# A change to a kernel

A Trainium2 kernel in raw Bass. Each change is traced through the code before it is run; then its result is given, and at the end why.

## The inputs

From the reference program:

~~~python
D_MODEL = 1024
BATCH = 1
SEQ = 1024
DEPTH = 1
HEAD_DIM = 64
SB_HEADS = 8
DIFF_HEADS = 4
SB_WIDTH = SB_HEADS * HEAD_DIM
DIFF_QK_WIDTH = DIFF_HEADS * 2 * HEAD_DIM
DIFF_V_WIDTH = DIFF_HEADS * 2 * HEAD_DIM
N_BRANCHES = 2
IN_WIDTH = 3 * SB_WIDTH + 2 * DIFF_QK_WIDTH + DIFF_V_WIDTH + N_BRANCHES * D_MODEL
D_FF = 4 * D_MODEL
BLOCK_Q = 128
ROPE_THETA = 10000.0
LN_EPS = 1e-5
RMS_EPS = 1e-5
DEEPNORM_ALPHA = (2.0 * DEPTH) ** 0.25
DEEPNORM_BETA = (8.0 * DEPTH) ** -0.25
kernel_name = "hybrid_stickbreak_diffattn_gated_deepnorm"
_drawn_inputs = setup_inputs
def setup_inputs(seed: int = 0) -> dict:
    key = jax.random.key(seed)
    ks = jax.random.split(key, 17)
    f32 = jnp.float32
    def dense(k, shape, fan_in, gain=1.0):
        return jax.random.normal(k, shape, f32) * (fan_in ** -0.5) * gain
    x = jax.random.normal(ks[0], (BATCH, SEQ, D_MODEL), f32)
    w_in = dense(ks[1], (DEPTH, D_MODEL, IN_WIDTH), D_MODEL)
    col_gain = np.ones((IN_WIDTH,), np.float32)
    col_gain[2 * SB_WIDTH:3 * SB_WIDTH] = DEEPNORM_BETA
    v_b_start = 3 * SB_WIDTH + 2 * DIFF_QK_WIDTH
    col_gain[v_b_start:v_b_start + DIFF_V_WIDTH] = DEEPNORM_BETA
    w_in = w_in * jnp.asarray(col_gain)
    w_branch_a = dense(ks[2], (DEPTH, SB_WIDTH, D_MODEL), SB_WIDTH, DEEPNORM_BETA)
    w_branch_b = dense(ks[3], (DEPTH, DIFF_V_WIDTH, D_MODEL), DIFF_V_WIDTH, DEEPNORM_BETA)
    w_out = dense(ks[4], (DEPTH, D_MODEL, D_MODEL), D_MODEL, DEEPNORM_BETA)
    lambda_q1 = 0.1 * jax.random.normal(ks[5], (DEPTH, HEAD_DIM), f32)
    lambda_k1 = 0.1 * jax.random.normal(ks[6], (DEPTH, HEAD_DIM), f32)
    lambda_q2 = 0.1 * jax.random.normal(ks[7], (DEPTH, HEAD_DIM), f32)
    lambda_k2 = 0.1 * jax.random.normal(ks[8], (DEPTH, HEAD_DIM), f32)
    subln_gain = 1.0 + 0.02 * jax.random.normal(ks[9], (DEPTH, 2 * HEAD_DIM), f32)
    ln1_gain = 1.0 + 0.02 * jax.random.normal(ks[10], (DEPTH, D_MODEL), f32)
    ln1_bias = 0.02 * jax.random.normal(ks[11], (DEPTH, D_MODEL), f32)
    w_ff1 = dense(ks[12], (DEPTH, D_MODEL, D_FF), D_MODEL, DEEPNORM_BETA)
    w_ff2 = dense(ks[13], (DEPTH, D_FF, D_MODEL), D_FF, DEEPNORM_BETA)
    ln2_gain = 1.0 + 0.02 * jax.random.normal(ks[14], (DEPTH, D_MODEL), f32)
    ln2_bias = 0.02 * jax.random.normal(ks[15], (DEPTH, D_MODEL), f32)
    return {"x": x, "w_in": w_in, "w_branch_a": w_branch_a, "w_branch_b": w_branch_b, "w_out": w_out,
            "lambda_q1": lambda_q1, "lambda_k1": lambda_k1, "lambda_q2": lambda_q2, "lambda_k2": lambda_k2,
            "subln_gain": subln_gain, "ln1_gain": ln1_gain, "ln1_bias": ln1_bias,
            "w_ff1": w_ff1, "w_ff2": w_ff2, "ln2_gain": ln2_gain, "ln2_bias": ln2_bias}
def setup_inputs(seed=0):
    import zlib
    import numpy as np
    out = dict(_drawn_inputs(seed))
    spreads = {}
    factors = {'lambda_q1': 200.0,
     'lambda_k1': 5.066,
     'lambda_q2': 7.383,
     'lambda_k2': 8.0,
     'subln_gain': 27.045,
     'ln1_gain': 8.082,
     'ln1_bias': 7.798,
     'ln2_gain': 23.935,
     'ln2_bias': 23.699,
     'w_branch_a': 2.901}
    for name, (base, spread) in spreads.items():
        noise = np.random.default_rng([zlib.crc32(name.encode()), seed]).standard_normal(out[name].shape)
        drawn = base * np.exp(spread * noise) if base else spread * noise
        out[name] = __import__('jax').numpy.asarray(drawn.astype(out[name].dtype))
    for name, factor in factors.items():
        out[name] = (out[name] * factor).astype(out[name].dtype)
    return out
~~~

## The kernel

This version passes the check below. Parts that the changes do not touch are left out, as marked.

~~~python
from contextlib import ExitStack
import numpy as np
import concourse.bass as bass
from concourse import mybir
F32 = mybir.dt.float32
F32R = mybir.dt.float32r
ALU = mybir.AluOpType
ACT = mybir.ActivationFunctionType
AX_X = mybir.AxisListType.X
P = 128
D = 1024
S = 1024
HD = 64
# ... lines 14 to 17 left out
SB_GROUPS = 4
GROUPS = 8
# ... lines 20 to 44 left out
class Group:
    def __init__(self, g, sb, tiles, rope):
        self.g, self.sb, self.tiles, self.rope = g, sb, tiles, rope
        self.batches = SB_BATCH if sb else DF_BATCH
        self.nunits = SB_UNITS if sb else DF_UNITS
        total = 48 * tiles
        self.head = 24 if sb else 30
        single = (sum(1 for v, _ in self.batches if v == u) == 1 for u, _ in self.batches)
        weight = np.cumsum([5 if one else 4 for one in single])
        self.until = [int(self.head + w * (total - self.head) // weight[-1]) for w in weight]
    def z(self, j):
        return self.g * 16 + j
    def unit(self, u):
        return self.g * 16 + u if self.sb else self.g * 8 + (u + 32)
    def tr(self, k):
        return self.g * 26 + k if self.sb else self.g * 14 + (k + 48)
    def tile(self, t):
        return self.g * 3 + (3 + t)
    def plain(self, t, h):
        if not self.rope:
            if isinstance(self.g, int) and self.g == GROUPS - 1:
                return 32 + 2 * t + h
            return self.g * 6 + (6 + 2 * t + h)
        return self.g * 2 + (24 - 6 + h)
    def roped(self, t, h):
        return self.g * 4 + (2 * t + h - 12)
    def is_rope(self, t):
        return self.rope and t < 2
    def halves_at(self, k):
        lo = 24 if k == 0 else self.until[k - 1]
        hi = self.until[k]
        return [i for i in range(1, 2 * self.tiles) if lo < 24 * (i + 1) <= hi]
class Chain:
    def __init__(self, eng, sem):
        self.eng, self.sem, self.base, self.n = eng, sem, 0, 0
    def __call__(self, ins):
        ins.then_inc(self.sem, 1)
        self.n += 1
    def sync(self):
        self.eng.wait_ge(self.sem, self.base + self.n)
    def link(self, ins):
        self(ins)
        self.sync()
    def loop(self, start, end, per, body):
        before = self.n
        with self.eng.Fori(start, end) as i:
            self.base, self.n = i * per + (before - start * per), 0
            body(i)
            assert self.n == per, f"the loop's body counts {self.n}, not {per}"
        self.base, self.n = 0, before + per * (end - start)
def layer_kernel(nc, x, w_in, w_branch_a, w_branch_b, w_out, lambda_q1, lambda_k1, lambda_q2,
                 lambda_k2, subln_gain, ln1_gain, ln1_bias, w_ff1, w_ff2, ln2_gain, ln2_bias,
                 consts, rope, out):
    with ExitStack() as ctx:
        base = (nc.sbuf_base + 63) // 64 * 64
        def at(name, kib, shape, dt=F32, off=0):
# ... lines 101 to 103 left out
        def sem(name):
            return ctx.enter_context(nc.semaphore(name))
# ... lines 106 to 110 left out
        q_st = [at(f"q_st{m}", 96 + 4 * m, [P, S], F32R) for m in range(2)]
        k_hi = [at(f"k_hi{m}", 104 + 4 * m, [P, S], F32R) for m in range(2)]
        k_lo = [at(f"k_lo{m}", 112 + 4 * m, [P, S], F32R) for m in range(2)]
# ... lines 114 to 117 left out
        sb_be = be + [y[:, 6, :], y[:, 7, :]]
        sb_om = om + [y[:, 4, :], y[:, 5, :]]
# ... lines 120 to 126 left out
        cs = at("cs", 156, [P, 2, S])
        w_raw = at("w_raw", 164, [P, KT, P])
        w_hi = [at(f"w_hi{s}", 168 + 8 * s, [P, KT, P], F32R) for s in range(3)]
        w_lo = [at(f"w_lo{s}", 172 + 8 * s, [P, KT, P], F32R) for s in range(3)]
        stage = [at(f"stage{t}", 192 + 4 * t, [P, S]) for t in range(3)]
        small = at("small", 204, [P, 4, P])
        ident, strict, loose, cap = (small[:, i, :] for i in range(4))
# ... lines 134 to 139 stand in the diff
        stats = [vecs[:, 160 + 12 * p:172 + 12 * p] for p in range(2)]
        aggr = [vecs[:, 184 + 2 * p:186 + 2 * p] for p in range(2)]
        ln_v, ln_s, ln_r, ln_t = ([vecs[:, 188 + 4 * i + p:189 + 4 * i + p] for p in range(2)]
                                  for i in range(4))
        lams = at("lams", 154, [P, 4, HD])
        res = at("res", 128, [P, KT, S])
        gains = at("gains", 160, [P, 2, D])
# ... lines 147 to 170 left out
        up_banks = [p_proj[:, 0, :], p_proj[:, 1, :], p_tr[:, :], p_av[:, :]]
        dn_banks = [p_z[0][:, 0:NH], p_z[0][:, NH:S], p_z[1][:, 0:NH], p_z[1][:, NH:S]]
        s_const, s_rope, s_lam = sem("s_const"), sem("s_rope"), sem("s_lam")
        s_x = [sem(f"s_x{b}") for b in range(TB)]
        s_one, s_zero = sem("s_one"), sem("s_zero")
        xt_turned, xt_hi, xt_lo = sem("xt_turned"), sem("xt_hi"), sem("xt_lo")
        lam_dots, lam_exps, lam_done = sem("lam_dots"), sem("lam_exps"), sem("lam_done")
# ... lines 178 to 186 stand in the diff
            sem("at_used"), sem("av_done"), sem("av_up"), sem("av_read"), sem("y_done"))
        sq_ready, ss_done, v_eps, v_root, rs_ready = (
            sem("sq_ready"), sem("ss_done"), sem("v_eps"), sem("v_root"), sem("rs_ready"))
        bc_done, yn_ready = sem("bc_done"), sem("yn_ready")
        ya_split, yb_hi, yb_split = sem("ya_split"), sem("yb_hi"), sem("yb_split")
        gate_ready, br_done, br_read, m_ready = (
            sem("gate_ready"), sem("br_done"), sem("br_read"), sem("m_ready"))
        s_gain1, s_gain2 = sem("s_gain1"), sem("s_gain2")
        wo_in = [sem("wo_in0"), sem("wo_in1")]
        wo_split, wo_done = sem("wo_split"), sem("wo_done")
        mt_hi, mt_lo, o_done, o_read = sem("mt_hi"), sem("mt_lo"), sem("o_done"), sem("o_read")
        row_in = [sem("row_in0"), sem("row_in1")]
        ln_var, ln_root, x1_ready, x1_kept = sem("ln_var"), sem("ln_root"), sem("x1_ready"), sem("x1_kept")
        x1_turned, x1_hi, x1_lo = sem("x1_turned"), sem("x1_hi"), sem("x1_lo")
        w1_in = [sem("w1_in0"), sem("w1_in1")]
        w2_in = [sem("w2_in0"), sem("w2_in1")]
        w1_hi, w1_lo, w2_hi, w2_lo = sem("w1_hi"), sem("w1_lo"), sem("w2_hi"), sem("w2_lo")
        up_done, up_relu, h_ready, h_hi, h_lo = (
            sem("up_done"), sem("up_relu"), sem("h_ready"), sem("h_hi"), sem("h_lo"))
        dn_done, dn_added = sem("dn_done"), sem("dn_added")
        f_ready = sem("f_ready")
        s_out = [sem("s_out0"), sem("s_out1")]
        dve_own = sem("dve_own")
# ... lines 210 to 217 left out
        LOOPED = SB_GROUPS - 1
# ... lines 219 to 224 left out
            return ap.rearrange("p (k c) -> p k c", k=n)
        def apart(eng):
            eng.wait_ge(s_one, 1)
        def wait_stage(eng, g, roped):
            if roped:
                eng.wait_ge(rp_done, g * 4 - 12)
            else:
# ... lines 232 to 239 stand in the diff
                    for i2 in range(len(G.batches))]
            if k < 2:
                if not (isinstance(g, int) and g == 0):
                    eng.wait_ge(av_done, G.unit(0))
                return
            p = k - 2
            if ends[p]:
                eng.wait_ge(av_done, G.unit(sum(ends[:p])) + 1)
            else:
                per = sum(not e for e in ends)
                before = sum(not e for e in ends[:p])
                start = g * 8 if G.sb else g * 4 + 16
                eng.wait_ge(at_used, start + (before + 1))
        block = ctx.enter_context(nc.Block())
        @block.sync
        def _(sp):
            sp.dma_start(small[:, :, :], consts.rearrange("p (i c) -> p i c", i=4)).then_inc(s_const, 16)
            sp.dma_start(y[:, 0, :], x_tok[0]).then_inc(s_x[0], 16)
            def load_tile(n, col):
                if not (isinstance(n, int) and n == 0):
                    sp.wait_ge(wt_lo, n)
                sp.dma_start(w_raw[:, :, :], w_in_v[:, :, bass.ds(col, P)]).then_inc(wt_in, 16)
            for t in range(3):
                load_tile(t, SB_W * t)
                if t == 0:
# ... lines 265 to 267 left out
                    for i, v in enumerate((lambda_q1, lambda_k1, lambda_q2, lambda_k2)):
                        sp.dma_start(lams[:, i, :], v.broadcast_to([P, HD])).then_inc(s_lam, 16)
            with sp.Fori(1, SB_GROUPS) as g:
                for t in range(3):
                    load_tile(g * 3 + t, g * P + SB_W * t)
            sp.dma_start(cs[:, :, :], rope).then_inc(s_rope, 16)
# ... lines 274 to 334 left out
        def _(pe):
            def half_matmuls(n_slot, h, last):
                o = p_proj[:, h, :]
                for k in range(KT):
                    cols = slice(h * NH, h * NH + NH)
# ... lines 340 to 347 left out
            def filler(G):
                for t in range(G.tiles):
                    n = G.tile(t)
                    for h in range(2):
                        if h == 0:
                            pe.wait_ge(wt_lo, n + 1)
                        if t == 0:
                            pe.wait_ge(pj_plain, G.g * 6 + (5 + h) if G.sb else G.g * 2 + (17 + h))
                        elif G.rope:
                            pe.wait_ge(rp_free, G.roped(t - 1, h) + 1)
# ... lines 358 to 360 left out
            def scores(g, j):
# ... lines 362 to 364 left out
                if not (isinstance(g, int) and g == 0 and j < 2):
                    pe.wait_ge(z_read, g * 16 + (j - 1))
                lhs = q_st[m][:, qb * P:(qb + 1) * P]
                for lo in range(0, width, NH):
                    w = max(min(width - lo, NH), 256)
                    pe.matmul(z[:, lo:lo + w], lhs, k_hi[m][:, lo:lo + w], start=True, stop=False)
                    mm = pe.matmul(z[:, lo:lo + w], lhs, k_lo[m][:, lo:lo + w], start=False, stop=True)
# ... lines 372 to 378 stand in the diff
                g = G.g
                fill = filler(G)
                done = [0]
                def fill_to(n):
                    while done[0] < n:
                        next(fill)
                        done[0] += 1
# ... lines 386 to 388 left out
                if G.sb:
# ... lines 390 to 392 left out
                pe.wait_ge(pj_plain, g * 6 + 6 if G.sb else g * 2 + 18)
                for vb in range(2):
                    if not (isinstance(g, int) and g == 0 and vb == 0):
                        pe.wait_ge(tr_read, G.tr(vb))
                    for i in range(4):
                        blk = 4 * vb + i
                        mm = pe.transpose(p_tr[:, i * P:(i + 1) * P], stage[2][:, blk * P:(blk + 1) * P], ident)
                    mm.then_inc(tr_done, 1)
                def turn(k):
# ... lines 402 to 408 stand in the diff
                        blk = 4 * b + i
                        w = sb_be[u % 4] if G.sb else df_e1[u % 3]
                        mm = pe.transpose(p_tr[:, i * P:(i + 1) * P], w[:, blk * P:(blk + 1) * P], ident)
                    mm.then_inc(tr_done, 1)
                def values(k):
                    u, b = G.batches[k]
                    qb = u // 2 if G.sb else u
# ... lines 416 to 418 left out
                    if b == 0 and not (isinstance(g, int) and g == 0 and u == 0):
                        pe.wait_ge(av_read, G.unit(u))
                    for i in range(n):
                        blk = 4 * b + i
                        if G.sb:
# ... lines 424 to 429 left out
                if not G.sb:
# ... lines 431 to 433 left out
                for k, (u, b) in enumerate(G.batches):
                    last_b = k + 1 == len(G.batches) or G.batches[k + 1][0] != u
# ... lines 436 to 438 left out
                    if G.sb:
                        if b == 0 and u + 3 < G.nunits:
                            scores(g, u + 3)
                    elif u + 2 < G.nunits:
# ... lines 443 to 447 left out
                if not (isinstance(g, int) and g == GROUPS - 1):
                    first_scores(g + 1)
                values(len(G.batches) - 1)
# ... lines 451 to 470 left out
            pe.wait_ge(s_zero, 4)
            first_scores(0)
            attention(Group(0, True, 3, False))
            with pe.Fori(1, SB_GROUPS - 1) as g:
                attention(Group(g, True, 3, False))
            attention(Group(SB_GROUPS - 1, True, 3, True))
            attention(Group(SB_GROUPS, False, 3, True))
            with pe.Fori(SB_GROUPS + 1, GROUPS - 1) as g:
                attention(Group(g, False, 3, True))
            attention(Group(GROUPS - 1, False, 2, False))
# ... lines 481 to 489 left out
            def branch(i, first, part):
                if part == 0:
                    pe.wait_ge(wt_lo, i * 3 + 27)
                for h in range(2):
                    if first:
                        pe.wait_ge(z_read, 128)
                    else:
                        pe.wait_ge(br_read, i * 2 + (part - 1))
# ... lines 498 to 571 left out
            def up(c, par, first=False):
                for h in range(2):
# ... lines 574 to 576 left out
                    for t in range(2):
# ... lines 578 to 584 left out
                        else:
                            o = up_banks[bank]
                            if isinstance(c, int) and c == 1:
# ... lines 588 to 590 left out
                        for k in range(KT):
                            cols = slice(h * NH, h * NH + NH)
# ... lines 593 to 596 left out
            def down(c, par):
# ... lines 598 to 600 left out
                for tb in range(TB):
                    for h in range(2):
                        n = 2 * tb + h
                        if isinstance(c, int) and c == 0 and n < 4:
# ... lines 605 to 608 left out
                        for t in range(2):
                            rws = slice(tb * P, tb * P + P)
                            cols = slice(h * NH, h * NH + NH)
# ... lines 612 to 626 left out
        def _(act):
            act.wait_ge(lam_dots, 1)
            act.activation(exps, dots, ACT.Exp).then_inc(lam_exps, 1)
            for n in range(2 * TB):
                tb, j = n // 2, n % 2
                act.wait_ge(xt_turned, n + 1)
                act.activation(xt_h[:, 4 * j:4 * j + 4, tb * P:(tb + 1) * P], by_block(x_banks[n % 8]),
                               ACT.Copy).then_inc(xt_hi, 1)
            def plain(n, h, dst, wait_dst):
                act.wait_ge(pj_done, n * 2 + (h + 1))
                wait_dst()
                act.activation(dst[:, h * NH:(h + 1) * NH], p_proj[:, h, :], ACT.Copy).then_inc(pj_plain, 1)
# ... lines 639 to 650 stand in the diff
                g = G.g
                def project_done(k):
                    for i in ([0] if k < 0 else G.halves_at(k)):
                        t, h = i // 2, i % 2
                        if G.is_rope(t):
                            act.wait_ge(pj_done, G.tile(t) * 2 + (h + 1))
                            if not (isinstance(g, int) and g == SB_GROUPS - 1 and i == 0):
                                act.wait_ge(rp_done, G.roped(t, h))
                            for qd in range(4):
                                mm = act.activation(swap[32 * qd:32 * qd + 32, :],
                                                    p_proj[32 * (qd ^ 1):32 * (qd ^ 1) + 32, h, :], ACT.Copy)
                            mm.then_inc(rp_swap, 1)
                        else:
                            def free():
                                if t == 2:
# ... lines 666 to 672 stand in the diff
                    act.wait_ge(qk_done, G.z(u) + 1)
                    if u < 4:
# ... lines 675 to 681 stand in the diff
                    qb = u // 2
                    if u >= 4:
                        last = max(k for k, x in enumerate(G.batches) if x[0] == u - 4)
                        act.wait_ge(tr_done, G.tr(last + 2) + 1)
                    act.activation(sb_be[u % 4][:, 0:(qb + 1) * P], p_z[u % 2][:, 0:(qb + 1) * P], ACT.Sigmoid,
                                   scale=SCALE).then_inc(z_read, 1)
                def exponentials(u, m):
                    act.wait_ge(pk_ready, G.z(2 * u + m) - 63)
                    if m == 0:
                        if u >= 3:
                            last = max(k for k, x in enumerate(G.batches) if x[0] == u - 3)
                            act.wait_ge(tr_done, G.tr(last + 2) + 1)
                        else:
                            act.wait_ge(tr_done, G.tr(0))
                            if u == 2:
                                act.wait_ge(av_done, G.unit(0))
# ... lines 698 to 700 left out
                def out_up(u):
                    if not G.sb:
                        apart(act)
                    act.wait_ge(av_done, G.unit(u) + 1)
                    if G.sb:
                        if not (isinstance(g, int) and g == 0 and u == 0):
                            act.wait_ge(av_read, G.unit(u))
                        act.activation(y_up[0:HD, :], p_av[HD:P, 0:256], ACT.Copy).then_inc(av_up, 1)
                    else:
                        act.activation(y[:, g, u * P:(u + 1) * P] if isinstance(g, int) else
                                       y[:, bass.ds(g, 1), u * P:(u + 1) * P].rearrange("p a c -> p (a c)"),
                                       p_av[:, 0:P], ACT.Copy).then_inc(av_read, 1)
                for u in range(3 if G.sb else 1):
                    if G.sb:
# ... lines 715 to 720 left out
                for vb in range(2):
                    act.wait_ge(tr_done, G.tr(vb) + 1)
                    if not (isinstance(g, int) and g == 0) and vb == 0:
                        act.wait_ge(av_done, G.unit(0))
                    if G.sb:
                        act.activation(v_st[:, 4 * vb:4 * vb + 4, :, 0:HD],
                                       p_tr[:, :].rearrange("p (b m d) -> p b m d", b=4, m=2),
                                       ACT.Copy).then_inc(tr_hi, 1)
                    else:
                        act.activation(v_f[:, 4 * vb:4 * vb + 4, :], by_block(p_tr[:, :]), ACT.Copy)\
                           .then_inc(tr_read, 1)
                if not G.sb:
                    exponentials(1, 0)
                    exponentials(1, 1)
                for k, (u, b) in enumerate(G.batches):
                    qb = u // 2 if G.sb else u
# ... lines 737 to 740 left out
                    if G.sb:
                        act.activation(a_t[:, k % 2, 0:n, 0, :], by_block(p_tr[:, 0:n * P], n), ACT.Copy)\
                           .then_inc(tr_hi, 1)
                    else:
                        act.activation(w_t[:, k % 2, 0:n * P], p_tr[:, 0:n * P], ACT.Copy).then_inc(tr_read, 1)
                    if b == 0 and u > 0:
                        out_up(u - 1)
                    if G.sb:
                        if b == 0 and u + 3 < G.nunits:
                            weights_om(u + 3)
                        if last_b and u + 3 < G.nunits:
                            weights_be(u + 3)
                    elif u + 2 < G.nunits:
                        if b == 0:
# ... lines 755 to 765 stand in the diff
            attention(Group(SB_GROUPS - 1, True, 3, True))
            attention(Group(SB_GROUPS, False, 3, True))
            with act.Fori(SB_GROUPS + 1, GROUPS - 1) as g:
                attention(Group(g, False, 3, True))
            attention(Group(GROUPS - 1, False, 2, False))
            act.wait_ge(av_read, 96)
            act.wait_ge(tr_done, 160)
# ... lines 773 to 776 left out
            for h in range(4):
                act.wait_ge(yn_ready, 2 * h + 2)
                act.activation(y_h[:, 4 + h, :], y[:, 4 + h, :], ACT.Copy).then_inc(yb_hi, 1)
            for t in range(2):
                act.wait_ge(pj_plain, 34 + 2 * t)
                act.activation(stage[t][:, :], stage[t][:, :], ACT.Sigmoid).then_inc(gate_ready, 1)
            def gates(i):
                for t in range(2):
                    for h in range(2):
# ... lines 786 to 788 left out
                        act.activation(stage[t][:, h * NH:(h + 1) * NH], p_proj[:, h, :], ACT.Sigmoid)\
# ... lines 790 to 792 left out
            def split_merged(tb, s, first):
# ... lines 794 to 800 left out
                act.activation(m_h[s][:, :, :], res_rows(tb), ACT.Copy).then_inc(mt_hi, 1)
# ... lines 802 to 804 left out
            def keep(tb, s):
# ... lines 806 to 808 left out
                act.activation(res_rows(tb), by_block(rows[s][:, :], 8), ACT.Copy, scale=ALPHA)\
                   .then_inc(x1_kept, 1)
                for j in range(2):
                    apart(act)
                    act.wait_ge(x1_turned, tb * 2 + (j + 1))
                    act.activation(xt_h[:, 4 * j:4 * j + 4, bass.ds(tb * P, P)], by_block(p_proj[:, j, :]),
                                   ACT.Copy).then_inc(x1_hi, 1)
# ... lines 816 to 827 left out
            def hidden(c, par, first=False, keep_last=False):
                for n in range(4):
# ... lines 830 to 838 left out
                    if not (isinstance(c, int) and c < 2) and n == 0:
                        act.wait_ge(dn_done, c * 16 - 16)
                    act.activation(h_h[par][t][:, h * NH:(h + 1) * NH], h_f[:, n % 2, :], ACT.Copy)\
# ... lines 842 to 851 left out
        def _(dve):
            own = Chain(dve, dve_own)
            def sub(o, a, b):
                return dve.tensor_tensor(o, a, b.bitcast(F32), ALU.subtract)
            dve.memset(one, 1.0).then_inc(s_one, 1)
            dve.wait_ge(s_lam, 5 * 16)
            own(dve.tensor_tensor(lams[:, 0, :], lams[:, 0, :], lams[:, 1, :], ALU.mult))
            own.link(dve.tensor_tensor(lams[:, 2, :], lams[:, 2, :], lams[:, 3, :], ALU.mult))
            dve.tensor_reduce(dots, lams[:, 0::2, :], AX_X, ALU.add).then_inc(lam_dots, 1)
            own.link(dve.tensor_scalar(g_sub, g_sub, 1.0 - LAM_INIT, None, ALU.mult))
# ... lines 862 to 864 left out
            for n in range(2 * TB):
# ... lines 866 to 868 left out
                sub(o, by_block(x_banks[n % 8]), xt_h[:, 4 * j:4 * j + 4, tb * P:(tb + 1) * P]).then_inc(xt_lo, 1)
                if n == 0:
                    split_tile(0, 16)
                if n == 8:
                    split_tile(1, 32)
            dve.wait_ge(lam_exps, 1)
            own.link(dve.tensor_scalar(n_lam, exps[:, 1:2], -LAM_INIT, None, ALU.add))
            own.link(dve.tensor_tensor(n_lam, n_lam, exps[:, 0:1], ALU.subtract))
            split_tile(2, 48)
            dve.wait_ge(pj_done, 2)
# ... lines 879 to 895 stand in the diff
                g = G.g
                def split_next(t):
                    n = G.tile(t)
                    dve.wait_ge(pj_done, n * 2 + 2)
                    last = isinstance(g, int) and g == GROUPS - 1
                    split_tile(t, n * 16 + (16 * 4 + (16 if last else 0)))
                def rope_half(t, h):
                    cols = slice(h * NH, h * NH + NH)
# ... lines 904 to 910 stand in the diff
                    dve.wait_ge(rp_sin, G.roped(t, h) + 1)
                    dve.wait_ge(rp_free, G.roped(t, h) + 1)
                    dve.tensor_tensor(stage[t][:, cols], stage[t][:, cols], swap[:, :], ALU.add)\
                       .then_inc(rp_done, 1)
                def weights(u):
# ... lines 916 to 929 stand in the diff
                    z = p_z[m]
                    dg = slice(u * P, (u + 1) * P)
                    own.link(dve.tensor_tensor(z[:, dg], z[:, dg], cap, ALU.min))
                    own.link(dve.tensor_reduce(peak[s][:, m:m + 1], z[:, 0:(u + 1) * P], AX_X, ALU.max))
                    dve.tensor_scalar(n_peak[s][:, m:m + 1], peak[s][:, m:m + 1], -SCALE, None, ALU.mult)\
                       .then_inc(pk_ready, 1)
                def combine(u):
# ... lines 937 to 939 left out
                    own.link(dve.reciprocal(e_inv[s], e_sum[s]))
                    own.link(dve.tensor_tensor(c_neg[s][:, 0:1], e_inv[s][:, 1:2], n_lam, ALU.mult))
                    e1, e2 = df_e1[u % 3], df_e2[u % 3]
                    own.link(dve.tensor_scalar(e2[:, 0:w], e2[:, 0:w], c_neg[s][:, 0:1], None, ALU.mult))
                    dve.scalar_tensor_tensor(out=e1[:, 0:w], in0=e1[:, 0:w], scalar=e_inv[s][:, 0:1],
                                             in1=e2[:, 0:w], op0=ALU.mult, op1=ALU.add).then_inc(a_ready, 1)
                def out_low(u):
                    m, qb = u % 2, u // 2
                    dve.wait_ge(av_up, G.unit(u) + 1)
                    dve.tensor_tensor(y_sum[0:HD, :], p_av[0:HD, 0:256], y_up[0:HD, :], ALU.add)\
                       .then_inc(av_read, 1)
                    dve.wait_ge(av_read, G.unit(u) + 1)
                    dst = (y[HD * m:HD * m + HD, g, qb * P:(qb + 1) * P] if isinstance(g, int) else
                           y[HD * m:HD * m + HD, bass.ds(g, 1), qb * P:(qb + 1) * P].rearrange("p a c -> p (a c)"))
                    dve.tensor_tensor(dst, y_sum[0:HD, 0:P], y_sum[0:HD, P:256], ALU.add).then_inc(y_done, 1)
                if G.sb:
                    for u in range(2):
                        weights(u)
                        product(u)
                    for vb in range(2):
                        dve.wait_ge(tr_hi, g * 26 + (vb + 1))
                        sub(v_st[:, 4 * vb:4 * vb + 4, :, HD:P],
                            p_tr[:, :].rearrange("p (b m d) -> p b m d", b=4, m=2),
                            v_st[:, 4 * vb:4 * vb + 4, :, 0:HD]).then_inc(tr_read, 1)
# ... lines 964 to 970 left out
                split_tile(2, g * 48 + (16 * 6 + (16 if isinstance(g, int) and g == GROUPS - 1 else 0)))
                if not G.sb:
                    for m in range(2):
                        peaks(1, m)
                for k, (u, b) in enumerate(G.batches):
                    qb = u // 2 if G.sb else u
                    n = min(4, qb + 1 - 4 * b)
                    last_b = 4 * b + n == qb + 1
                    if G.sb:
                        dve.wait_ge(tr_hi, g * 26 + (k + 3))
                        sub(a_t[:, k % 2, 0:n, 1, :], by_block(p_tr[:, 0:n * P], n), a_t[:, k % 2, 0:n, 0, :])\
# ... lines 982 to 984 left out
                        if b == 0 and u + 2 < G.nunits:
                            weights(u + 2)
                        if last_b and u + 2 < G.nunits:
                            product(u + 2)
                    else:
                        if b == 0 and u + 1 < G.nunits:
                            combine(u + 1)
                        if b == 0 and u + 2 < G.nunits:
# ... lines 993 to 1000 stand in the diff
                        if i in (1, 3):
# ... lines 1002 to 1010 stand in the diff
            attention(Group(GROUPS - 1, False, 2, False))
            dve.wait_ge(y_done, 64)
            dve.wait_ge(qk_done, 128)
            dve.wait_ge(av_done, 96)
            for t in range(4):
                own.link(dve.tensor_copy(y_h[:, t, :], y[:, t, :]))
                sub(y_l[:, t, :], y[:, t, :], y_h[:, t, :]).then_inc(ya_split, 1)
            dve.wait_ge(ss_done, 1)
            dve.tensor_scalar(rs_v, p_tr[:, 0:32], 1.0 / P, EPS, ALU.mult, ALU.add).then_inc(v_eps, 1)
            dve.wait_ge(v_root, 1)
            dve.wait_ge(v_eps, 1)
            own.link(dve.reciprocal(rs, rs_t))
            own.link(dve.tensor_tensor(ss, rs_v, rs, ALU.mult))
            own.link(dve.tensor_tensor(ss, ss, rs, ALU.mult))
            own.link(dve.tensor_scalar(ss, ss, -0.5, 1.5, ALU.mult, ALU.add))
            dve.tensor_tensor(rs, rs, ss, ALU.mult).then_inc(rs_ready, 1)
            for h in range(4):
                for j in range(2):
                    cols = slice(j * NH, j * NH + NH)
                    dve.wait_ge(bc_done, 2 * h + j + 1)
                    dve.wait_ge(sq_ready, h + 1)
                    dve.scalar_tensor_tensor(out=y[:, 4 + h, cols], in0=y[:, 4 + h, cols], scalar=g_sub,
                                             in1=p_proj[:, j, :], op0=ALU.mult, op1=ALU.mult)\
                        .then_inc(yn_ready, 1)
                dve.wait_ge(yb_hi, h + 1)
                sub(y_l[:, 4 + h, :], y[:, 4 + h, :], y_h[:, 4 + h, :]).then_inc(yb_split, 1)
            def merge(i, tiles, branch_next):
                for t in range(2):
                    dve.wait_ge(br_done, i * 2 + (t + 1))
                    if isinstance(i, int) and i == 0:
# ... lines 1041 to 1043 left out
                    dve.tensor_tensor(stage[t][:, :], stage[t][:, :], p_z[t][:, :], ALU.mult).then_inc(br_read, 1)
                dve.wait_ge(br_read, i * 2 + 2)
                dst = res[:, i, :] if isinstance(i, int) else \
                    res[:, bass.ds(i, 1), :].rearrange("p a c -> p (a c)")
                dve.tensor_tensor(dst, stage[0][:, :], stage[1][:, :], ALU.add).then_inc(m_ready, 1)
# ... lines 1049 to 1058 left out
            def merged_low(tb, s):
                dve.wait_ge(mt_hi, tb + 1)
                sub(m_l[s][:, :, :], res_rows(tb), m_h[s][:, :, :]).then_inc(mt_lo, 1)
            def wo_tile(k):
                dve.wait_ge(wo_in[k % 2], 16 * (k // 2 + 1))
                own.link(dve.tensor_copy(wo_h[:, k, :], wo_raw[:, k % 2, :]))
                sub(wo_l[:, k, :], wo_raw[:, k % 2, :], wo_h[:, k, :]).then_inc(wo_split, 1)
            def norm_stats(tb, s, base_n):
                for h in range(2):
                    own(dve.bn_stats(stats[s][:, 6 * h:6 * h + 6], rows[s][:, h * NH:(h + 1) * NH]))
                own.sync()
                dve.memset(ln_t[s], 0.0)
                own.link(dve.bn_aggr(aggr[s], stats[s]))
# ... lines 1072 to 1074 left out
                own.link(dve.reciprocal(ln_r[s], ln_s[s]))
                own.link(dve.tensor_tensor(ln_t[s], ln_v[s], ln_r[s], ALU.mult))
                own.link(dve.tensor_tensor(ln_t[s], ln_t[s], ln_r[s], ALU.mult))
                own.link(dve.tensor_scalar(ln_t[s], ln_t[s], -0.5, 1.5, ALU.mult, ALU.add))
                own.link(dve.tensor_tensor(ln_r[s], ln_r[s], ln_t[s], ALU.mult))
                own.link(dve.scalar_tensor_tensor(out=rows[s][:, :], in0=rows[s][:, :], scalar=aggr[s][:, 0:1],
                                                  in1=gains[:, 0, :], op0=ALU.subtract, op1=ALU.mult))
                return dve.scalar_tensor_tensor(out=rows[s][:, :], in0=rows[s][:, :], scalar=ln_r[s],
                                                in1=gains[:, 1, :], op0=ALU.mult, op1=ALU.add)
            def layer_norm1(tb, s, count):
                for h in range(2):
# ... lines 1086 to 1089 left out
                    dve.scalar_tensor_tensor(out=rows[s][:, cols], in0=rows[s][:, cols], scalar=ALPHA,
                                             in1=p_z[s][:, cols], op0=ALU.mult, op1=ALU.add).then_inc(o_read, 1)
# ... lines 1092 to 1125 left out
            def hidden(c, n, first=False):
# ... lines 1127 to 1130 left out
                dve.scalar_tensor_tensor(out=h_f[:, n % 2, :], in0=o, scalar=0.0, in1=relu[:, n % 2, :],
                                         op0=ALU.max, op1=ALU.mult).then_inc(h_ready, 1)
            def hidden_low(c, par, n):
                h, t = n // 2, n % 2
                dve.wait_ge(h_hi, c * 4 + (n + 1))
                cols = slice(h * NH, h * NH + NH)
                sub(h_l[par][t][:, cols], h_f[:, n % 2, :], h_h[par][t][:, cols]).then_inc(h_lo, 1)
# ... lines 1138 to 1179 left out
            def layer_norm2(j, first=False):
                for s in range(2):
# ... lines 1182 to 1184 left out
                    for h in range(2):
                        dve.wait_ge(dn_done, tb * 2 + (16 * (FC - 1) + h + 1))
                        cols = slice(h * NH, h * NH + NH)
# ... lines 1188 to 1192 left out
            own.loop(1, TB // 2, 18, layer_norm2)
        @block.gpsimd
        def _(pool):
            for m in range(2):
                r = slice(HD * (1 - m), HD * (1 - m) + HD)
                pool.memset(k_lo[m][r, :].bitcast(F32), 0.0).then_inc(s_zero, 2)
            pool.wait_ge(s_zero, 4)
            def tile_low(n, slot):
                pool.wait_ge(wt_hi, n + 1)
                pool.tensor_tensor(w_lo[slot][:, :, :], w_raw[:, :, :], w_hi[slot][:, :, :].bitcast(F32),
                                   ALU.subtract).then_inc(wt_lo, 1)
            def sines(G, t, h):
                pool.wait_ge(rp_swap, G.roped(t, h) + 1)
                pool.tensor_tensor(swap[:, :], swap[:, :], cs[:, 1, h * NH:(h + 1) * NH], ALU.mult)\
# ... lines 1207 to 1232 stand in the diff
            attention(Group(SB_GROUPS - 1, True, 3, True))
            attention(Group(SB_GROUPS, False, 3, True))
            with pool.Fori(SB_GROUPS + 1, GROUPS - 1) as g:
                attention(Group(g, False, 3, True))
            attention(Group(GROUPS - 1, False, 2, False))
            with pool.Fori(0, KT - 2) as i:
                tile_low(i * 3 + 29, 2)
# ... lines 1240 to 1242 left out
            def up_low(c, t):
                pool.wait_ge(w1_hi, c * 2 + (t + 1))
                pool.tensor_tensor(w1_l[t][:, :, :], w1_raw[t][:, :, :], w1_h[t][:, :, :].bitcast(F32),
                                   ALU.subtract).then_inc(w1_lo, 1)
            def down_low(c, t):
                pool.wait_ge(w2_hi, c * 2 + (t + 1))
                pool.tensor_tensor(w2_l[t][:, :], w2_raw[t][:, :], w2_h[t][:, :].bitcast(F32),
                                   ALU.subtract).then_inc(w2_lo, 1)
# ... lines 1251 to 1263 left out
def kernel(**inputs):
# ... lines 1265 to 1270 left out
    small, rope = const_arrays()
    arrays["consts"], arrays["rope"] = small, rope
# ... lines 1273 to 1278 left out
~~~

## The check

Each version is built for the chip and then run in the instruction-level simulator with its race detector on. The run must end, and the outputs must be finite and agree with the reference within bounds. A version can fail by a data race, a semaphore race, a deadlock, NaN or inf, wrong values, a read of memory that it has not written, or a refusal by the build. The simulator fills memory that was never written with NaN and refuses most reads of bytes that still belong to an earlier tile.

## Change 1, to the kernel above

~~~diff
--- before.py
+++ after.py
@@ -134,6 +134,7 @@
         vecs = at("vecs", 206, [P, 256])
         one, n_lam, g_sub = (vecs[:, i:i + 1] for i in range(3))
         dots, exps = vecs[:, 4:6], vecs[:, 6:8]
+        idle = vecs[:, 3:4]
         peak, n_peak, e_sum, e_inv, c_neg = (
             [vecs[:, 8 + 4 * i + 2 * p:10 + 4 * i + 2 * p] for p in range(2)] for i in range(5))
         ss, rs, rs_t, rs_v = (vecs[:, 32 + 32 * i:64 + 32 * i] for i in range(4))
@@ -178,9 +179,10 @@
         wt_in, wt_hi, wt_lo = sem("wt_in"), sem("wt_hi"), sem("wt_lo")
         pj_done, pj_plain = sem("pj_done"), sem("pj_plain")
         rp_swap, rp_free, rp_sin, rp_done = sem("rp_swap"), sem("rp_free"), sem("rp_sin"), sem("rp_done")
-        st_act, st_dve = sem("st_act"), sem("st_dve")
+        st_act, st_dve, st_pool = sem("st_act"), sem("st_dve"), sem("st_pool")
+        pool_idle = sem("pool_idle")
         qk_done, om_ready, z_read = sem("qk_done"), sem("om_ready"), sem("z_read")
-        be_masked = sem("be_masked")
+        be_masked, om_scanned, a_even, a_odd = sem("be_masked"), sem("om_scanned"), sem("a_even"), sem("a_odd")
         pk_ready, a_ready = sem("pk_ready"), sem("a_ready")
         tr_done, tr_hi, tr_read = sem("tr_done"), sem("tr_hi"), sem("tr_read")
         at_used, av_done, av_up, av_read, y_done = (
@@ -232,8 +234,16 @@
                 eng.wait_ge(pj_plain, g * 6 + 4)
             if not (isinstance(g, int) and g == 0):
                 eng.wait_ge(qk_done, g * 16)
-        def stacks_at(G, u, b):
-            return (u, b) == ((13, 0) if G.sb else (6, 0)) and not (isinstance(G.g, int) and G.g == GROUPS - 1)
+        def wait_weights(eng, G, u):
+            if G.sb:
+                eng.wait_ge((a_even, a_odd)[u % 2], G.g * 8 + (u // 2 + 1))
+            else:
+                eng.wait_ge(a_ready, G.g * 8 + (u + 1 - 32))
+        def stack_part(G, k):
+            if isinstance(G.g, int) and G.g == GROUPS - 1:
+                return None
+            part = k - (17 if G.sb else 8)
+            return part if 0 <= part < 3 else None
         def at_free(eng, G, k):
             g = G.g
             ends = [max(i for i, x in enumerate(G.batches) if x[0] == G.batches[i2][0]) == i2
@@ -372,7 +382,8 @@
                 mm.then_inc(qk_done, 1)
             def first_scores(g):
                 pe.wait_ge(st_act, g * 4 + 4)
-                pe.wait_ge(st_dve, g * 6 + 6)
+                pe.wait_ge(st_dve, g * 4 + 4)
+                pe.wait_ge(st_pool, g * 2 + 2)
                 scores(g, 0)
                 scores(g, 1)
             def attention(G):
@@ -402,7 +413,7 @@
                     u, b = G.batches[k]
                     qb = u // 2 if G.sb else u
                     if b == 0:
-                        pe.wait_ge(a_ready, G.unit(u) + 1)
+                        wait_weights(pe, G, u)
                     pe.wait_ge(tr_read, G.tr(k + 2))
                     n = min(4, qb + 1 - 4 * b)
                     for i in range(n):
@@ -639,12 +650,14 @@
             for t in range(3):
                 for h in range(2):
                     plain(t, h, stage[t], lambda: None)
-            def stacks(g, roped):
-                wait_stage(act, g, roped)
-                for m in range(2):
-                    r = slice(HD * m, HD * m + HD)
-                    act.activation(q_st[m][r, :], stage[0][r, :], ACT.Copy).then_inc(st_act, 1)
-                for m in range(2):
+            def stacks(g, roped, part):
+                if part == 0:
+                    wait_stage(act, g, roped)
+                    for m in range(2):
+                        r = slice(HD * m, HD * m + HD)
+                        act.activation(q_st[m][r, :], stage[0][r, :], ACT.Copy).then_inc(st_act, 1)
+                if part > 0:
+                    m = part - 1
                     r, o = slice(HD * m, HD * m + HD), slice(HD * (1 - m), HD * (1 - m) + HD)
                     act.activation(k_hi[m][o, :], stage[1][r, :], ACT.Copy).then_inc(st_act, 1)
             def attention(G):
@@ -666,7 +679,8 @@
                                     act.wait_ge(tr_done, G.tr(2))
                                 else:
                                     act.wait_ge(st_act, g * 4 + 4)
-                                    act.wait_ge(st_dve, g * 6 + 6)
+                                    act.wait_ge(st_dve, g * 4 + 4)
+                                    act.wait_ge(st_pool, g * 2 + 2)
                             plain(G.tile(t), h, stage[t], free)
                 def weights_om(u):
                     qb = u // 2
@@ -675,7 +689,7 @@
                         if not (isinstance(g, int) and g == 0) and u == 0:
                             act.wait_ge(tr_done, G.tr(0))
                     else:
-                        act.wait_ge(a_ready, G.unit(u - 4) + 1)
+                        wait_weights(act, G, u - 4)
                     act.activation(sb_om[u % 4][:, 0:(qb + 1) * P], p_z[u % 2][:, 0:(qb + 1) * P], ACT.Sigmoid,
                                    scale=-SCALE).then_inc(om_ready, 1)
                 def weights_be(u):
@@ -755,11 +769,12 @@
                             exponentials(u + 2, 0)
                         if last_b:
                             exponentials(u + 2, 1)
-                    if stacks_at(G, u, b):
-                        stacks(g + 1, G.rope)
+                    if stack_part(G, k) is not None:
+                        stacks(g + 1, G.rope, stack_part(G, k))
                     project_done(k)
                 out_up(G.nunits - 1)
-            stacks(0, False)
+            for part in range(3):
+                stacks(0, False, part)
             attention(Group(0, True, 3, False))
             with act.Fori(1, SB_GROUPS - 1) as g:
                 attention(Group(g, True, 3, False))
@@ -879,17 +894,14 @@
             split_tile(0, 64)
             dve.wait_ge(pj_done, 4)
             split_tile(1, 80)
-            def stacks(g, roped):
-                wait_stage(dve, g, roped)
-                if isinstance(g, int) and g == 0:
-                    dve.wait_ge(s_zero, 4)
+            def stacks(g, roped, part):
                 rr = [slice(HD * m, HD * m + HD) for m in range(2)]
-                for m in range(2):
-                    dve.tensor_copy(k_hi[m][rr[m], :], stage[1][rr[m], :]).then_inc(st_dve, 1)
-                for m in range(2):
-                    dve.wait_ge(st_dve, g * 6 + (m + 1))
-                    sub(k_lo[m][rr[m], :], stage[1][rr[m], :], k_hi[m][rr[m], :]).then_inc(st_dve, 1)
-                for m in range(2):
+                if part == 0:
+                    wait_stage(dve, g, roped)
+                    for m in range(2):
+                        dve.tensor_copy(k_hi[m][rr[m], :], stage[1][rr[m], :]).then_inc(st_dve, 1)
+                if part > 0:
+                    m = part - 1
                     dve.wait_ge(st_act, g * 4 + (m + 1))
                     sub(q_st[m][rr[1 - m], :], stage[0][rr[m], :], q_st[m][rr[m], :]).then_inc(st_dve, 1)
             def attention(G):
@@ -904,7 +916,8 @@
                     dve.wait_ge(rp_swap, G.roped(t, h) + 1)
                     if t == 0 and h == 0:
                         dve.wait_ge(st_act, g * 4 + 4)
-                        dve.wait_ge(st_dve, g * 6 + 6)
+                        dve.wait_ge(st_dve, g * 4 + 4)
+                        dve.wait_ge(st_pool, g * 2 + 2)
                         dve.wait_ge(s_rope, 16)
                     dve.tensor_tensor(stage[t][:, cols], p_proj[:, h, :], cs[:, 0, cols], ALU.mult)\
                        .then_inc(rp_free, 1)
@@ -916,14 +929,20 @@
                     o, w = sb_om[u % 4], u // 2 * P
                     dg = o[:, w:w + P][:, ::-1]
                     dve.wait_ge(om_ready, G.unit(u) + 1)
-                    own.link(dve.tensor_tensor_scan(dg, dg, loose[:, ::-1], 1.0, ALU.mult, ALU.max))
+                    scan = dve.tensor_tensor_scan(dg, dg, loose[:, ::-1], 1.0, ALU.mult, ALU.max)
                     if w:
+                        own.link(scan)
                         rest = o[:, 0:w][:, ::-1]
-                        own.link(dve.tensor_tensor_scan(rest, rest, rest, o[:, w:w + 1], ALU.mult, ALU.bypass))
+                        scan = dve.tensor_tensor_scan(rest, rest, rest, o[:, w:w + 1], ALU.mult, ALU.bypass)
+                    if u % 2:
+                        scan.then_inc(om_scanned, 1)
+                    else:
+                        own.link(scan)
                 def product(u):
                     o, e, w = sb_om[u % 4], sb_be[u % 4], (u // 2 + 1) * P
-                    dve.wait_ge(be_masked, G.unit(u) + 1)
-                    dve.tensor_tensor(e[:, 0:w - 1], e[:, 0:w - 1], o[:, 1:w], ALU.mult).then_inc(a_ready, 1)
+                    if u % 2 == 0:
+                        dve.wait_ge(be_masked, G.unit(u) + 1)
+                        dve.tensor_tensor(e[:, 0:w - 1], e[:, 0:w - 1], o[:, 1:w], ALU.mult).then_inc(a_even, 1)
                 def peaks(u, m):
                     s = u % 2
                     dve.wait_ge(qk_done, G.z(2 * u + m) + 1)
@@ -993,8 +1012,8 @@
                             peaks(u + 2, 0)
                         if last_b and u + 2 < G.nunits:
                             peaks(u + 2, 1)
-                    if stacks_at(G, u, b):
-                        stacks(g + 1, G.rope)
+                    if stack_part(G, k) is not None:
+                        stacks(g + 1, G.rope, stack_part(G, k))
                     for i in G.halves_at(k):
                         if G.is_rope(i // 2):
                             rope_half(i // 2, i % 2)
@@ -1002,9 +1021,10 @@
                             split_next(i // 2)
                 if G.sb:
                     out_low(G.nunits - 1)
-            stacks(0, False)
+            for part in range(3):
+                stacks(0, False, part)
             attention(Group(0, True, 3, False))
-            own.loop(1, SB_GROUPS - 1, 30, lambda g: attention(Group(g, True, 3, False)))
+            own.loop(1, SB_GROUPS - 1, 22, lambda g: attention(Group(g, True, 3, False)))
             attention(Group(SB_GROUPS - 1, True, 3, True))
             attention(Group(SB_GROUPS, False, 3, True))
             own.loop(SB_GROUPS + 1, GROUPS - 1, 56, lambda g: attention(Group(g, False, 3, True)))
@@ -1207,26 +1227,50 @@
                     .then_inc(rp_sin, 1)
             for t in range(5):
                 tile_low(t, t % 3)
+            def low_keys(g):
+                pool.memset(idle, 0.0).then_inc(pool_idle, 1)
+                pool.wait_ge(pool_idle, g + 1)
+                for m in range(2):
+                    r = slice(HD * m, HD * m + HD)
+                    if m:
+                        pool.wait_ge(st_pool, g * 2 + 1)
+                    pool.wait_ge(st_dve, g * 4 + (m + 1))
+                    pool.tensor_tensor(k_lo[m][r, :], stage[1][r, :], k_hi[m][r, :].bitcast(F32), ALU.subtract)\
+                        .then_inc(st_pool, 1)
+                pool.wait_ge(st_pool, g * 2 + 2)
             def mask(G, u):
                 e = sb_be[u % 4][:, u // 2 * P:(u // 2 + 1) * P]
                 pool.wait_ge(z_read, G.z(u) + 1)
                 pool.tensor_tensor(e, e, strict, ALU.mult).then_inc(be_masked, 1)
+            def product(G, u):
+                o, e, w = sb_om[u % 4], sb_be[u % 4], (u // 2 + 1) * P
+                pool.wait_ge(om_scanned, G.g * 8 + (u // 2 + 1))
+                pool.wait_ge(be_masked, G.unit(u) + 1)
+                pool.tensor_tensor(e[:, 0:w - 1], e[:, 0:w - 1], o[:, 1:w], ALU.mult).then_inc(a_odd, 1)
             def attention(G):
                 if G.sb:
                     for u in range(3):
                         mask(G, u)
+                        if u == 1:
+                            product(G, 1)
                 if G.is_rope(0):
                     pool.wait_ge(s_rope, 16)
                     sines(G, 0, 0)
                 tile_low(G.g * 3 + 5, 2)
                 for k, (u, b) in enumerate(G.batches):
-                    if G.sb and u + 3 < G.nunits and (k + 1 == len(G.batches) or G.batches[k + 1][0] != u):
-                        mask(G, u + 3)
+                    if G.sb and (k + 1 == len(G.batches) or G.batches[k + 1][0] != u):
+                        if u % 2 and u + 2 < G.nunits:
+                            product(G, u + 2)
+                        if u + 3 < G.nunits:
+                            mask(G, u + 3)
+                    if stack_part(G, k) == 0:
+                        low_keys(G.g + 1)
                     for i in G.halves_at(k):
                         if G.is_rope(i // 2):
                             sines(G, i // 2, i % 2)
                         if i in (1, 3):
                             tile_low(G.tile(i // 2) + 3, i // 2)
+            low_keys(0)
             attention(Group(0, True, 3, False))
             with pool.Fori(1, SB_GROUPS - 1) as g:
                 attention(Group(g, True, 3, False))
~~~

### Trace

1. The hunks, in order.
 - `idle = vecs[:, 3:4]` names one column of `vecs`.
 - New semaphores: `st_pool`, `pool_idle`, `om_scanned`, `a_even`, `a_odd`.
 - `stacks_at` gives way to `wait_weights` and `stack_part` (batches k = 17, 18, 19 for SB and 8, 9, 10 for DF).
 - PE: `first_scores` waits `st_dve` g*4+4 and `st_pool` g*2+2; `turn` uses `wait_weights`.
 - ACT: `stacks` is cut in three parts; `free` gains `st_pool`; `weights_om` uses `wait_weights`.
 - DVE: `stacks` loses the `k_lo` subtraction and the `s_zero` wait; `rope_half` gains `st_pool`; odd scans increment `om_scanned`; only even products remain; the loop count goes from 30 to 22.
 - GpSimd: `low_keys` (writes `idle`, `k_lo`) and `product` for odd u.

2. `idle`. Columns 0 to 2 are `one, n_lam, g_sub`, and `dots` starts at 4, so column 3 has no other printed name. The only writer is `pool.memset(idle, 0.0)`, and `pool.wait_ge(pool_idle, g + 1)` follows each one. Calls are `low_keys(0)` and then G.g+1 for groups 0 to 6: counts 1 to 8 match g+1. Nothing reads it.

3. Operands of `low_keys`. For m=1 it uses rows 64 to 127 of `k_lo[1]`, `stage[1]` and `k_hi[1]`, all SBUF, F32R out and a bitcast input, the form `tile_low` already uses. The Trainium skill bars GpSimd from PSUM only; none is touched here. The odd `product` is an in-place multiply over SBUF, with `o[:, 1:w]` in another buffer; for u=1, w=128 and 127 columns.

4. Does DVE's removed `s_zero` wait leave `k_lo` unprotected? The zero rows are HD*(1-m), written by GpSimd, which itself executes `pool.wait_ge(s_zero, 4)` before anything else. `k_lo`'s other rows are now written by GpSimd too, and PE has `pe.wait_ge(s_zero, 4)` before `first_scores(0)`. The removed wait has no remaining use on DVE, since its `k_hi` and `q_st` are not zeroed there.

5. Counts of `st_dve`. Part 0 gives g*4+1 and +2 (two `k_hi` copies), part 1 gives +3, part 2 gives +4. GpSimd waits `g * 4 + (m + 1)`, so exactly copy m. `st_pool` gives 2 per group, and the m=1 wait of g*2+1 is its own first increment. Group 7: `st_dve` 32, `st_pool` 16; the waits at g=7 ask 32 and 16. `st_act` is still 2+1+1 = 4, and DVE's parts 1 and 2 wait g*4+1 and g*4+2, the two `q_st` copies.

6. Is `stage[1]` complete when GpSimd reads it, and is `k_lo` free? DVE's part 0 runs `wait_stage` (`pj_plain` or `rp_done`, then `qk_done` at g*16) before the copies that GpSimd waits on. So both the stage write and the last PE reads of `k_lo` precede it. Overwriting `stage[1]`: ACT's `free` and DVE's first rope half both wait `st_pool, g * 2 + 2`; later rope halves follow that wait on DVE. The next `k_hi` copy waits `qk_done`, behind scores that waited `st_pool`.

7. Can part 0 at k=17 wait for something its own engine does later? SB batches are 8 singles (u=0 to 7) and 16 in pairs, 24 in all, so k=16 is (12,0), k=17 is (12,1), k=18 and 19 are u=13. `until` is 24 + w*120/104. Half i=3 needs 96, so w at least 62.4; k=13 gives w=64. ACT's four stage halves, or DVE's four rope halves, are therefore handled at k=13 or earlier. For DF, 30 + w*114/52 reaches 96 at w=32, k=6, before 8.

8. The `qk_done` part at k=17. PE issues `scores(g, 15)` at u=12, b=0, thus k=16. That needs `z_read` for unit 13, from `weights_be(13)` at ACT's k=13. ACT and DVE reach k=17 only after PE's turn of 17, which comes after the k=16 step. For DF the last scores are issued at u=5 (k=6 or 7). No wait points forward.

9. GpSimd blocked in `low_keys` at k=17: does DVE need GpSimd further on? DVE's k=17 step runs `product(14)` first, which needs `be_masked` for unit 14; `mask(14)` stands at the end of u=11, k=15. GpSimd's own k=17 step runs `mask(15)` first, whose `z_read` comes from ACT's `weights_be(15)`, placed before ACT's `stacks`. Sines for i up to 3 are behind at k=13. The next odd product, 15, stands at k=19; PE needs it for u=15 only. `first_scores(g + 1)` comes after the batch loop, past k=19 and k=10. No cycle appears.

10. Start-up order. GpSimd reaches `low_keys(0)` after `tile_low` 0 to 4. Tiles 3 and 4 are split by DVE with `split_tile(0, 64)` and `split_tile(1, 80)`, both before `stacks(0...)`. DVE then waits `pj_plain` 4 and copies. PE's first scores wait for `st_pool` 2. This resolves forward.

11. Odd products. Unit 1 runs after `mask(1)`; units 3, 5 ... 15 run at the last batch of u = 1, 3 ... 13. That is 8 per group, in order, so `a_odd` reaches g*8+(u//2+1). `mask(u+2)` was issued at u-1, and `be_masked` is waited for besides. `om_scanned`: DVE calls `weights` for 1, 3 ... 15, each incrementing once on its final scan, again 8. For example unit 11: DVE scans at u=9, b=0 (k=10), GpSimd multiplies at k=11, and ACT's `weights_om(15)` needs it at k=16. Unit 15 in looped group 2 needs `om_scanned` 24, and both 8-per-group formulas give 24.

12. Do the two scans of an odd unit stay ordered? With w nonzero the first is still `own.link(scan)`, and only the last goes to `om_scanned`. Its result is read only by GpSimd. For u=1 there is one scan. Even units still link the last scan before `product` reads it on DVE.

13. The loop constant: u=0 links once; u=2,4...14 link twice, 14; u=1 none; u=3...15 once, 7. The sum is 22, matching `own.loop(1, SB_GROUPS - 1, 22`. The DF body's own count is untouched at 56.

14. Reuse of `sb_om` and `sb_be`. ACT's `weights_om(u)` for u at least 4 waits product u-4 through the parity semaphore. `weights_be` waits `tr_done` of u-4, and PE's turn waited for that product. For units 0 to 3 of a new group, `tr_done, G.tr(0)` covers every turn of the previous group, including the odd products 13 and 15. The first DF group waits `tr_done, G.tr(0)` as well, so the aliases in `y` are free too.

15. `a_ready` now counts DF only: group 4, u=0 asks 32+1-32 = 1; group 7, u=7 asks 56+8-32 = 32, the total of `combine`. The printed users are all changed. Some lines around `combine` and the DF exponentials are left out, and the diff does not alter them.

16. The riskiest access is GpSimd's `k_lo` subtraction reading `stage[1]` away from its writer. It is closed before by `pool.wait_ge(st_dve, g * 4 + (m + 1))` behind `wait_stage`, and after by the `st_pool` waits on PE, ACT and DVE. No fault was found in the counts, the schedule or the loop constant. The forecast is a pass, with remaining doubt only in unprinted lines.

Verdict before the run: it passes the check (chance of passing: 88 in 100).

### Result

The version passed the check.

## Why change 1 passed

A near version failed with a data race:

~~~text
RaceCondition: Serialization hazard (Pool instruction with Q7 core 4 reading SBUF partitions 64-79 then Pool instruction with Q7 core 0 reading SBUF partitions 64-79): the earlier instruction is Pool instruction #12 and engine Pool is only synchronized with Pool instructions through #11 when the current instruction issues; two Q7 cores both reading, or both writing, the same 16 SBUF partitions at the same time can corrupt data and hang the Pool engine (seen on trn2 hardware). Make the Pool engine wait for the earlier instruction's completion before it issues the current one.
Earlier instruction:
[cut]
~~~

From that version to this one:

~~~diff
--- before.py
+++ after.py
@@ -135,4 +135,5 @@
         one, n_lam, g_sub = (vecs[:, i:i + 1] for i in range(3))
         dots, exps = vecs[:, 4:6], vecs[:, 6:8]
+        idle = vecs[:, 3:4]
         peak, n_peak, e_sum, e_inv, c_neg = (
             [vecs[:, 8 + 4 * i + 2 * p:10 + 4 * i + 2 * p] for p in range(2)] for i in range(5))
@@ -180,4 +181,5 @@
         rp_swap, rp_free, rp_sin, rp_done = sem("rp_swap"), sem("rp_free"), sem("rp_sin"), sem("rp_done")
         st_act, st_dve, st_pool = sem("st_act"), sem("st_dve"), sem("st_pool")
+        pool_idle = sem("pool_idle")
         qk_done, om_ready, z_read = sem("qk_done"), sem("om_ready"), sem("z_read")
         be_masked, om_scanned, a_even, a_odd = sem("be_masked"), sem("om_scanned"), sem("a_even"), sem("a_odd")
@@ -1227,9 +1229,14 @@
                 tile_low(t, t % 3)
             def low_keys(g):
+                pool.memset(idle, 0.0).then_inc(pool_idle, 1)
+                pool.wait_ge(pool_idle, g + 1)
                 for m in range(2):
                     r = slice(HD * m, HD * m + HD)
+                    if m:
+                        pool.wait_ge(st_pool, g * 2 + 1)
                     pool.wait_ge(st_dve, g * 4 + (m + 1))
                     pool.tensor_tensor(k_lo[m][r, :], stage[1][r, :], k_hi[m][r, :].bitcast(F32), ALU.subtract)\
                         .then_inc(st_pool, 1)
+                pool.wait_ge(st_pool, g * 2 + 2)
             def mask(G, u):
                 e = sb_be[u % 4][:, u // 2 * P:(u // 2 + 1) * P]
~~~

The case could most easily have broken at the m=1 pass of `low_keys`, whose operands start at partition 64. The message gives the rule: two Q7 cores must not read, or write, the same 16 partitions at once. Cores count from the operand's start, so core 0 serves 64-79 there, while in a full-height instruction core 4 does.

The near version's message names core 4 reading 64-79, then core 0. The later instruction is `k_lo[m][r, :]` with m=1. The earlier is not printed; likely the full-height `tile_low` before `low_keys(0)`. `st_dve` orders DVE's copies, not that earlier Pool instruction.

The passing version issues `pool.memset(idle, 0.0)` and `pool.wait_ge(pool_idle, g + 1)`. The memset starts at partition 0 and spans all eight cores. The Trainium skill says each core takes the next instruction after its own share, and completion needs all eight, so that wait drains earlier Pool work.

`st_pool, g * 2 + 1` drains m=0. `st_pool, g * 2 + 2` covers the mirrored case, m=1 followed by a full-height instruction; removing either alone is not run. At start-up the half-height memsets are followed by `pool.wait_ge(s_zero, 4)`. Before the change, DVE did this subtraction.

On a chip. No chip run of this version is shown, and a pass in the simulator leaves that open.

The trace in hindsight. The forecast was right, but the trace never met the core hazard. Step 2 came nearest: it counted the `pool_idle` waits to 8 and did not ask what an unread memset was for.

Step 3 is false: "bars GpSimd from PSUM only". The Trainium skill also warns that consecutive Pool instructions are no barrier between Q7 cores; the start-64 operand needed that test. Step 4 is false: "before anything else". Two `pool.memset` calls precede that wait.

Steps 7 and 13 recount correctly: 62.4 reached at 64, and 1+14+7 = 22. The schedule steps assume the unprinted batch tables and other left-out lines; the pass settles those doubts for the simulator.

To carry over. When work moves to GpSimd on operands starting at partition 64, check that Pool waits for its earlier full-height instructions before, and for the half-height one after, since the cores are counted from the operand's start. A dummy write followed by a wait may be that guard.
